# Moving the down-projection factor combinations from the Vector engine to GpSimd, with the sign of one factor folded into the superblock's first addition

A Trainium2 kernel in raw Bass, reviewed for correctness before it was run.

## The reference

~~~python
import jax, jax.numpy as jnp
from jax import lax
import numpy as np
D_MODEL = 2048
BATCH = 1
SEQ = 512
DEPTH = 1
DEC_BATCH = 1
DEC_SEQ = 64
PAST_LEN = 512
CHUNK = 64
HEAD_DIM = 128
D_A = D_MODEL // 2
N_BLOCKS_A = D_A // HEAD_DIM
H_B = D_MODEL // 4 // HEAD_DIM
H_C = D_MODEL // 4 // HEAD_DIM
D_B = H_B * HEAD_DIM
D_C = H_C * HEAD_DIM
D_MIX = D_A + D_B + D_C
CONV_W = 4
LRU_C = 8.0
N_PREV_CHUNKS = 8
BAND = N_PREV_CHUNKS * CHUNK
REL_CLIP = 256
N_REL = 2 * REL_CLIP + 1
D_FF = 4 * D_MODEL
D_IN = 2 * D_A + 3 * D_B + 3 * D_C + H_C
SPLITS = (D_A, 2 * D_A, 2 * D_A + D_B, 2 * D_A + 2 * D_B, 2 * D_A + 3 * D_B,
          2 * D_A + 3 * D_B + D_C, 2 * D_A + 3 * D_B + 2 * D_C, 2 * D_A + 3 * D_B + 3 * D_C)
ALPHA = (2 * DEPTH) ** 0.25
BETA = (8 * DEPTH) ** -0.25
Q_BLOCK = 128
SCALE = HEAD_DIM ** -0.5
LN_EPS = 1e-5
NEG = -1e30
kernel_name = "hybrid_streaming_encoder_step"
def _layer_norm(x, g, b):
    xf = x.astype(jnp.float32)
    mu = jnp.mean(xf, -1, keepdims=True)
    var = jnp.mean(jnp.square(xf - mu), -1, keepdims=True)
    return ((xf - mu) * lax.rsqrt(var + LN_EPS) * g + b).astype(x.dtype)
def _rms_norm(x, g):
    xf = x.astype(jnp.float32)
    return (xf * lax.rsqrt(jnp.mean(xf * xf, -1, keepdims=True) + LN_EPS) * g).astype(x.dtype)
def _project(x, w_in, b_forget):
    B, T = x.shape[:2]
    a_x, a_g, bq, bk, bv, cq, ck, cv, cf = jnp.split(jnp.einsum('btd,de->bte', x, w_in), SPLITS, axis=-1)
    heads = lambda t, n: t.reshape(B, T, n, HEAD_DIM)
    logf = jax.nn.log_sigmoid((cf + b_forget).astype(jnp.float32))
    return (a_x, a_g, heads(bq, H_B), heads(bk, H_B), heads(bv, H_B),
            heads(cq, H_C), heads(ck, H_C), heads(cv, H_C), logf)
def _lin_combine(c1, c2):
    a1, b1 = c1
    a2, b2 = c2
    return a1 * a2, a2 * b1 + b2
def _rglru(xa, conv_buf, h0, w_conv, b_conv, w_ra, b_ra, w_rx, b_rx, lam, reset_first):
    B, T, _ = xa.shape
    xe = jnp.concatenate([conv_buf.astype(xa.dtype), xa], axis=1)
    xc = b_conv + sum(w_conv[j] * xe[:, j:j + T] for j in range(CONV_W))
    xb = xc.reshape(B, T, N_BLOCKS_A, HEAD_DIM)
    r = jax.nn.sigmoid(jnp.einsum('btnd,nde->btne', xb, w_ra).reshape(B, T, D_A) + b_ra)
    i = jax.nn.sigmoid(jnp.einsum('btnd,nde->btne', xb, w_rx).reshape(B, T, D_A) + b_rx)
    log_a = -LRU_C * r.astype(jnp.float32) * jax.nn.softplus(-lam.astype(jnp.float32))
    a = jnp.exp(log_a)
    mult = jnp.sqrt(-jnp.expm1(2.0 * log_a))
    if reset_first:
        mult = mult.at[:, 0].set(1.0)
    u = mult * (i * xc).astype(jnp.float32)
    u = u.at[:, 0].add(a[:, 0] * h0.astype(jnp.float32))
    _, h = lax.associative_scan(_lin_combine, (a, u), axis=1)
    return h, xe[:, -(CONV_W - 1):], h[:, -1]
def _rel_bias(table, dist):
    return table[:, jnp.clip(dist, -REL_CLIP, REL_CLIP) + REL_CLIP].astype(jnp.float32)
def _band_prompt(q, k, v, rel_table):
    B, S = q.shape[:2]
    nc = S // CHUNK
    nk = (N_PREV_CHUNKS + 1) * CHUNK
    qc = q.reshape(B, nc, CHUNK, H_B, HEAD_DIM)
    pad = jnp.zeros((B, N_PREV_CHUNKS, CHUNK, H_B, HEAD_DIM), k.dtype)
    kp = jnp.concatenate([pad, k.reshape(B, nc, CHUNK, H_B, HEAD_DIM)], axis=1)
    vp = jnp.concatenate([pad, v.reshape(B, nc, CHUNK, H_B, HEAD_DIM)], axis=1)
    kband = jnp.concatenate([kp[:, j:j + nc] for j in range(N_PREV_CHUNKS + 1)], axis=2)
    vband = jnp.concatenate([vp[:, j:j + nc] for j in range(N_PREV_CHUNKS + 1)], axis=2)
    qi = jnp.arange(CHUNK)[:, None]
    km = jnp.arange(nk)[None, :]
    bias = _rel_bias(rel_table, BAND + qi - km)
    valid = (jnp.arange(nc)[:, None] * CHUNK - BAND + jnp.arange(nk)[None, :]) >= 0
    s = jnp.einsum('bnqhd,bnkhd->bnhqk', qc, kband).astype(jnp.float32) * SCALE + bias[None, None]
    s = jnp.where(valid[None, :, None, None, :], s, NEG)
    p = jax.nn.softmax(s, axis=-1).astype(v.dtype)
    o = jnp.einsum('bnhqk,bnkhd->bnqhd', p, vband)
    return o.reshape(B, S, D_B)
def _band_sample(q, k_new, v_new, k_cache, v_cache, rel_table):
    B, T = q.shape[:2]
    n_c = k_cache.shape[1]
    k = jnp.concatenate([k_cache.astype(k_new.dtype), k_new], axis=1)
    v = jnp.concatenate([v_cache.astype(v_new.dtype), v_new], axis=1)
    pos_k = jnp.concatenate([jnp.arange(n_c) - n_c, jnp.arange(T)])
    bias = _rel_bias(rel_table, jnp.arange(T)[:, None] - pos_k[None, :])
    s = jnp.einsum('bqhd,bkhd->bhqk', q, k).astype(jnp.float32) * SCALE + bias[None]
    p = jax.nn.softmax(s, axis=-1).astype(v.dtype)
    return jnp.einsum('bhqk,bkhd->bqhd', p, v).reshape(B, T, D_C)
def _fox_attend(q, fq, tq, k, v, fk, tk):
    s = jnp.einsum('bqhd,bkhd->bhqk', q, k).astype(jnp.float32) * SCALE
    s = s + (jnp.swapaxes(fq, 1, 2)[..., :, None] - jnp.swapaxes(fk, 1, 2)[..., None, :])
    s = jnp.where(tk[None, :] <= tq[:, None], s, NEG)
    p = jax.nn.softmax(s, axis=-1).astype(v.dtype)
    return jnp.einsum('bhqk,bkhd->bqhd', p, v)
def _fox_prompt(q, k, v, logf):
    B, S = q.shape[:2]
    F = jnp.cumsum(logf.astype(jnp.float32), axis=1)
    nb = S // Q_BLOCK
    qb = q.reshape(B, nb, Q_BLOCK, H_C, HEAD_DIM).transpose(1, 0, 2, 3, 4)
    fb = F.reshape(B, nb, Q_BLOCK, H_C).transpose(1, 0, 2, 3)
    tq = jnp.arange(S).reshape(nb, Q_BLOCK)
    tk = jnp.arange(S)
    o = lax.map(lambda blk: _fox_attend(blk[0], blk[1], blk[2], k, v, F, tk), (qb, fb, tq))
    return o.transpose(1, 0, 2, 3, 4).reshape(B, S, D_C)
def _fox_sample(q, k_new, v_new, logf_new, k_cache, v_cache, logf_cache):
    B, T = q.shape[:2]
    P = k_cache.shape[1]
    k = jnp.concatenate([k_cache.astype(k_new.dtype), k_new], axis=1)
    v = jnp.concatenate([v_cache.astype(v_new.dtype), v_new], axis=1)
    F = jnp.cumsum(jnp.concatenate([logf_cache.astype(jnp.float32), logf_new], axis=1), axis=1)
    o = _fox_attend(q, F[:, P:], P + jnp.arange(T), k, v, F, jnp.arange(P + T))
    return o.reshape(B, T, D_C)
def _finish_layer(x, y_a, y_b, y_c, g_mix, w_out, ln1_g, ln1_b, w_up, w_down, ln2_g, ln2_b):
    y = jnp.concatenate([_rms_norm(y_a, g_mix[:D_A]),
                         _rms_norm(y_b, g_mix[D_A:D_A + D_B]),
                         _rms_norm(y_c, g_mix[D_A + D_B:])], axis=-1)
    x = _layer_norm(ALPHA * x + jnp.einsum('btm,md->btd', y, w_out), ln1_g, ln1_b)
    hdn = jnp.square(jax.nn.relu(jnp.einsum('btd,df->btf', x, w_up)))
    return _layer_norm(ALPHA * x + jnp.einsum('btf,fd->btd', hdn, w_down), ln2_g, ln2_b)
def setup_inputs(seed: int = 0) -> dict:
    key = jax.random.key(seed)
    ks = jax.random.split(key, 32)
    f32 = jnp.float32
    nrm = lambda k, shape, s: jax.random.normal(k, shape, f32) * s
    band_rows = min(BAND, PAST_LEN)
    u = jax.random.uniform(ks[15], (DEPTH, D_A), f32, minval=0.9, maxval=0.999)
    a_base = u ** (1.0 / LRU_C)
    lru_lambda = jnp.log(a_base) - jnp.log1p(-a_base)
    return {
        "x_prompt": nrm(ks[0], (BATCH, SEQ, D_MODEL), 1.0),
        "x_sample": nrm(ks[1], (DEC_BATCH, DEC_SEQ, D_MODEL), 1.0),
        "state_conv": nrm(ks[2], (DEPTH, DEC_BATCH, CONV_W - 1, D_A), 1.0),
        "state_lru": nrm(ks[3], (DEPTH, DEC_BATCH, D_A), 0.5),
        "cache_band_k": nrm(ks[4], (DEPTH, DEC_BATCH, band_rows, H_B, HEAD_DIM), 1.0),
        "cache_band_v": nrm(ks[5], (DEPTH, DEC_BATCH, band_rows, H_B, HEAD_DIM), 1.0),
        "cache_fox_k": nrm(ks[6], (DEPTH, DEC_BATCH, PAST_LEN, H_C, HEAD_DIM), 1.0),
        "cache_fox_v": nrm(ks[7], (DEPTH, DEC_BATCH, PAST_LEN, H_C, HEAD_DIM), 1.0),
        "cache_fox_logf": jax.nn.log_sigmoid(nrm(ks[8], (DEPTH, DEC_BATCH, PAST_LEN, H_C), 1.0) + 4.0),
        "w_in": nrm(ks[9], (DEPTH, D_MODEL, D_IN), D_MODEL ** -0.5),
        "w_conv": nrm(ks[10], (DEPTH, CONV_W, D_A), CONV_W ** -0.5),
        "b_conv": nrm(ks[11], (DEPTH, D_A), 0.02),
        "w_rg_a": nrm(ks[12], (DEPTH, N_BLOCKS_A, HEAD_DIM, HEAD_DIM), HEAD_DIM ** -0.5),
        "b_rg_a": nrm(ks[13], (DEPTH, D_A), 0.02),
        "w_rg_x": nrm(ks[14], (DEPTH, N_BLOCKS_A, HEAD_DIM, HEAD_DIM), HEAD_DIM ** -0.5),
        "b_rg_x": nrm(ks[16], (DEPTH, D_A), 0.02),
        "lru_lambda": lru_lambda,
        "rel_bias": nrm(ks[17], (DEPTH, H_B, N_REL), 0.2),
        "b_forget": jax.random.uniform(ks[18], (DEPTH, H_C), f32, minval=2.0, maxval=6.0),
        "g_mix": 1.0 + nrm(ks[19], (DEPTH, D_MIX), 0.02),
        "w_out": nrm(ks[20], (DEPTH, D_MIX, D_MODEL), BETA * D_MIX ** -0.5),
        "ln1_g": 1.0 + nrm(ks[21], (DEPTH, D_MODEL), 0.02),
        "ln1_b": nrm(ks[22], (DEPTH, D_MODEL), 0.02),
        "w_up": nrm(ks[23], (DEPTH, D_MODEL, D_FF), D_MODEL ** -0.5),
        "w_down": nrm(ks[24], (DEPTH, D_FF, D_MODEL), BETA * D_FF ** -0.5),
        "ln2_g": 1.0 + nrm(ks[25], (DEPTH, D_MODEL), 0.02),
        "ln2_b": nrm(ks[26], (DEPTH, D_MODEL), 0.02),
    }
def reference(x_prompt, x_sample, state_conv, state_lru, cache_band_k, cache_band_v,
              cache_fox_k, cache_fox_v, cache_fox_logf, w_in, w_conv, b_conv, w_rg_a, b_rg_a,
              w_rg_x, b_rg_x, lru_lambda, rel_bias, b_forget, g_mix, w_out, ln1_g, ln1_b,
              w_up, w_down, ln2_g, ln2_b):
    xp, xs = x_prompt, x_sample
    Bp, S = xp.shape[:2]
    n_band_p = min(BAND, S)
    p_conv, p_lru, p_bk, p_bv, p_fk, p_fv, p_fl = [], [], [], [], [], [], []
    s_conv, s_lru, s_bk, s_bv, s_fk, s_fv, s_fl = [], [], [], [], [], [], []
    for l in range(DEPTH):
        lru_w = (w_conv[l], b_conv[l], w_rg_a[l], b_rg_a[l], w_rg_x[l], b_rg_x[l], lru_lambda[l])
        out_w = (g_mix[l], w_out[l], ln1_g[l], ln1_b[l], w_up[l], w_down[l], ln2_g[l], ln2_b[l])
        a_x, a_g, bq, bk, bv, cq, ck, cv, logf = _project(xp, w_in[l], b_forget[l])
        h, buf, h_last = _rglru(a_x, jnp.zeros((Bp, CONV_W - 1, D_A), xp.dtype),
                                jnp.zeros((Bp, D_A), jnp.float32), *lru_w, reset_first=True)
        y_a = h.astype(xp.dtype) * jax.nn.gelu(a_g)
        y_b = _band_prompt(bq, bk, bv, rel_bias[l])
        y_c = _fox_prompt(cq, ck, cv, logf)
        xp = _finish_layer(xp, y_a, y_b, y_c, *out_w)
        p_conv.append(buf)
        p_lru.append(h_last)
        p_bk.append(bk[:, S - n_band_p:])
        p_bv.append(bv[:, S - n_band_p:])
        p_fk.append(ck)
        p_fv.append(cv)
        p_fl.append(logf)
        a_x, a_g, bq, bk, bv, cq, ck, cv, logf = _project(xs, w_in[l], b_forget[l])
        h, buf, h_last = _rglru(a_x, state_conv[l], state_lru[l], *lru_w, reset_first=False)
        y_a = h.astype(xs.dtype) * jax.nn.gelu(a_g)
        y_b = _band_sample(bq, bk, bv, cache_band_k[l], cache_band_v[l], rel_bias[l])
        y_c = _fox_sample(cq, ck, cv, logf, cache_fox_k[l], cache_fox_v[l], cache_fox_logf[l])
        xs = _finish_layer(xs, y_a, y_b, y_c, *out_w)
        s_conv.append(buf)
        s_lru.append(h_last)
        s_bk.append(bk)
        s_bv.append(bv)
        s_fk.append(ck)
        s_fv.append(cv)
        s_fl.append(logf)
    st = lambda xs_list: jnp.stack(xs_list, axis=0)
    return (xp, xs,
            st(p_conv), st(p_lru), st(p_bk), st(p_bv), st(p_fk), st(p_fv), st(p_fl),
            st(s_conv), st(s_lru), st(s_bk), st(s_bv), st(s_fk), st(s_fv), st(s_fl))
_drawn_inputs = setup_inputs
def setup_inputs(seed=0):
    import zlib
    import numpy as np
    out = dict(_drawn_inputs(seed))
    spreads = {}
    factors = {'cache_fox_logf': 3.941,
     'b_rg_a': 8.0,
     'b_rg_x': 7.335,
     'g_mix': 6.185,
     'ln1_b': 2.686,
     'ln2_g': 2.724,
     'ln2_b': 2.899}
    for name, (base, spread) in spreads.items():
        noise = np.random.default_rng([zlib.crc32(name.encode()), seed]).standard_normal(out[name].shape)
        drawn = base * np.exp(spread * noise) if base else spread * noise
        out[name] = __import__('jax').numpy.asarray(drawn.astype(out[name].dtype))
    for name, factor in factors.items():
        out[name] = (out[name] * factor).astype(out[name].dtype)
    return out
~~~

## The kernel before

This version passed the check below.

Parts that the change does not touch are left out, as marked.

~~~python
import concourse.bass as bass
from concourse import mybir
from contextlib import ExitStack
F32, F32R = mybir.dt.float32, mybir.dt.float32r
ALU, ACT, AX = mybir.AluOpType, mybir.ActivationFunctionType, mybir.AxisListType
D, SEQ, DEC, PAST, HD, DA, DFF = 2048, 512, 64, 512, 128, 1024, 8192
TOK, HALF = SEQ + DEC, (SEQ + DEC) // 2
KT = D // 128
NA = DA // 128
NH = 4
CONV = 4
NREL, CLIP = 513, 256
D_IN = 2 * DA + 6 * NH * HD + NH
F_COL = D_IN - NH
ALPHA, SCALE, EPS, NEG = 2.0 ** 0.25, HD ** -0.5, 1e-5, -1e30
GELU0 = 0.7978845608028654
GELU1 = GELU0 * 0.044715
F_SPLIT = 384
UK, UC = 8, 256
G_A = 0
G_B = G_A + 8
G_O1 = G_B + 12
# ... lines 23 to 25 left out
G_S = G_1B + 40
N_SUPER, N_BLOCK = 3, 4
U_SUPER = 7 * N_BLOCK
G_D = G_S + N_SUPER * U_SUPER // 2
F_PLAIN, FT = 2 * N_SUPER, 8
G_D7 = G_D + 4
N_O2, N_1A, N_1B, N_S, N_D, N_D7 = 2 * G_O2, 2 * G_1A, 2 * G_1B, 2 * G_S, 2 * G_D, 2 * G_D7
N_SB = 16
N_ALL = N_SB + N_SUPER * N_BLOCK
P_A = ((1, 0), (0, 0), (0, 1), (0, 2), (0, 3), (1, 1), (1, 2), (1, 3))
N_DEEP = 20
LOADS_1A = N_DEEP // 4 + (2 * N_SB - N_DEEP) // 2
LOADS_S = G_1A + LOADS_1A
LOADS_D = LOADS_S + 3 * N_SUPER
C_O1 = G_O1
C_O2 = C_O1 + 8
SHIFT = (8, -8)
BLK = UK * HALF
TT = 5
LAST = ((256, TOK, (2, 3, 4)), (0, 256, (0, 1)))
N_LAST = 16
XW = 584
CW = 580
S_AT = SEQ + CONV - 1
S_LEN = [128, 256, 384, SEQ, PAST + DEC]
S_OFF = [0, 128, 384, 768, 1280]
S_ALL = sum(S_LEN)
BW = 640
REV = BW - 1 - CLIP
EW = 768
def encoder_step(nc, x_prompt, x_sample, state_conv, state_lru, band_k, band_v, fox_k, fox_v, fox_logf,
# ... lines 57 to 61 left out
    with ctx:
        def sb(name, shape, dt=F32):
            return ctx.enter_context(nc.sbuf_tensor(name, shape, dt))
        def sem(name):
            return ctx.enter_context(nc.semaphore(name))
        class Region:
            def __init__(self):
                self.stack = ExitStack()
            def sb(self, name, shape, dt=F32):
                return self.stack.enter_context(nc.sbuf_tensor(name, shape, dt))
            def close(self):
                self.stack.close()
        RAW = [sb(f"raw{s}", [128, UK, UC]) for s in range(2)]
        WH = [sb(f"w_hi{s}", [128, UK, UC], F32R) for s in range(2)]
        WL = [sb(f"w_lo{s}", [128, UK, UC], F32R) for s in range(2)]
# ... lines 77 to 83 left out
        LROW = sb("last_rows", [64, 128])
# ... lines 85 to 87 left out
        LFT = sb("logf_rows", [128, 5, NH])
        FQ = sb("f_rows", [128, 5, NH])
        MV = sb("row_mean_var", [128, TT, 2])
        RST = sb("row_rstd", [128, TT])
        sb("align_64_bytes", [128, 24])
        GM, L1G, L1B = (VT1[:, 16 * i:16 * i + 16] for i in range(3))
        WC, BC = VT1[:, 48:80], VT1[:, 80:88]
        H0, SC = VT2[:, 16:24], VT2[:, 24:48]
        r = Region()
        M = r.sb("band_bias", [128, NH, BW])
        r.close()
        r = Region()
        BF = r.sb("fox_bias", [128, S_ALL])
# ... lines 101 to 105 left out
        VV = [r.sb(f"v_tile{q}", [128, 2, HALF]) for q in range(2)]
        CQ = [r.sb(f"c_tile{q}", [128, 2, HALF]) for q in range(2)]
        ST = r.sb("row_stats", [128, TT, 8, 6])
# ... lines 109 to 111 left out
        XL = r.sb("x_lo", [128, KT, TOK], F32R)
# ... lines 113 to 120 left out
        ROW_S = r.sb("y_rows_s", [DEC, D])
        GR, BR = r.sb("ln2_g_rows", [128, D]), r.sb("ln2_b_rows", [128, D])
        r.close()
        R = sb("resid", [128, KT, TOK])
        r = Region()
        XH = r.sb("x_hi", [128, KT, TOK], F32R)
        r.close()
        r = Region()
        YH = r.sb("y_hi", [128, KT, TOK], F32R)
        r.close()
        r = Region()
        SQ = [r.sb(f"ln1_sq{p}", [128, UK, HALF]) for p in range(2)]
# ... lines 133 to 141 left out
        H_EVEN = [r.sb(f"h_{p}_even", [128, FT, TOK], F32R) for p in ("hi", "lo")]
# ... lines 143 to 145 left out
        HR_EVEN = r.sb("h_even", [128, FT, TOK])
        r.close()
        r = Region()
        ROWS = r.sb("y_rows", [128, 4, D])
# ... lines 150 to 152 left out
        S = r.sb("scores", [128, S_ALL])
        PT = r.sb("probs_t", [128, 4, SEQ])
        PTS = r.sb("probs_t_s", [128, 5, DEC])
# ... lines 156 to 158 left out
        XROW = r.sb("x_rows", [128, 4, D])
        VR1 = r.sb("vec_rows1", [96, 128])
        VR2 = r.sb("vec_rows2", [48, 128])
        CFL = r.sb("cache_logf", [128, 4, NH])
        r.close()
        r = Region()
        YF = r.sb("y_f32", [128, KT, TOK])
        r.close()
        r = Region()
        YL = r.sb("y_lo", [128, KT, TOK], F32R)
# ... lines 169 to 171 left out
        STG = r.sb("stage", [128, 2, TOK])
        GI = r.sb("gelu_in", [128, TOK])
        TH = r.sb("gelu_tanh", [128, TOK])
        GG = r.sb("gelu_gg", [128, TOK])
        FP = r.sb("f_cum_prompt", [NH, TOK])
        FS = r.sb("f_cum_sample", [NH, PAST + DEC])
        SSA = r.sb("ss_a", [128, TOK])
        r.close()
        r = Region()
        NS = r.sb("ln1_sum", [128, HALF])
        ND, RS = (r.sb(n, [128, HALF]) for n in ("ln1_sd", "ln1_rstd"))
# ... lines 183 to 192 left out
        RAWX = [r.sb(f"raw_extra{s}", [128, UK, UC]) for s in range(2)]
        r.close()
        ACC = sb("acc", [128, KT, TOK])
        r = Region()
        XROWS = r.sb("x_rows_s", [DEC, D])
        REL = r.sb("rel_table", [NH, NREL])
        EXT = r.sb("rel_reversed", [NH, EW])
        r.sb("x_lo_gap", [128, NA * XW - D - NREL - EW])
        ZT, ZA, ZB, ZC = (r.sb(n, [NH, TOK]) for n in ("z", "za", "zb", "zc"))
        CL = r.sb("cache_logf_t", [NH, PAST])
        LZ = r.sb("lz", [128, 4, NA])
        FRAW = r.sb("w_forget", [128, KT, NH])
        FW = r.sb("w_forget_split", [128, 2 * NH * KT + 128], F32R)
# ... lines 206 to 209 left out
        XA = r.sb("conv_in", [128, NA, XW])
        XC, TR, TI, AA, T1, UX, HS = (r.sb(n, [128, CW]) for n in ("xc", "tr", "ti", "a", "t1", "u", "h"))
        WRA, WRX = (r.sb(n, [128, HD]) for n in ("w_ra", "w_rx"))
        r.close()
        r = Region()
        QF, KF, VF = ([r.sb(f"{n}{i}", [128, TOK]) for i in range(2)] for n in "qkv")
        KC = r.sb("kc", [128, 4, HD])
        VC = [r.sb(f"vc{i}", [128, 4, HD]) for i in range(2)]
        FB = r.sb("f_all", [128, SEQ + PAST + DEC])
        KCT = r.sb("kct", [128, PAST])
        VT, KTM = ([r.sb(f"{n}t{i}", [128, 5, HD]) for i in range(2)] for n in "vk")
# ... lines 221 to 232 left out
        H_ODD = [r.sb(f"h_{p}_odd", [128, FT, TOK], F32R) for p in ("hi", "lo")]
# ... lines 234 to 236 left out
        HR_ODD = r.sb("h_odd", [128, FT, TOK])
        r.close()
        sb("region_h", [128, KT * TOK])
        PS = ctx.enter_context(nc.psum_tensor("psum", [128, 8, 512], F32))
        PSF = PS[:, :, :].rearrange("p b c -> p (b c)")
        F4 = [E4[:, UK:KT, HALF:TOK], E4[:, UK:KT, 0:HALF]]
        HB, HR = [H_EVEN, H_ODD], [HR_EVEN, HR_ODD]
# ... lines 244 to 246 left out
        HSD = nc.dram_tensor("h_scratch", [DFF // 128, 128, TOK], F32).ap()
        VS = nc.dram_tensor("v_scratch", [N_ALL, 128, 2, HALF], F32).ap()
        YD = nc.dram_tensor("down_scratch", [KT, 128, TOK], F32).ap()
        XS = nc.dram_tensor("x1_scratch", [KT, 128, TOK], F32).ap()
        QS = nc.dram_tensor("qkv_scratch", [6 * NH, 128, TOK], F32).ap()
        EXD = nc.dram_tensor("rel_reversed_dram", [NH, EW], F32).ap()
        FD = nc.dram_tensor("f_dram", [NH, SEQ + PAST + DEC], F32).ap()
        REP = nc.dram_tensor("rel_repeated", [NH, 128, EW], F32).ap()
# ... lines 255 to 428 left out
        def _(sp):
# ... lines 430 to 488 left out
            def load_1b(it, q):
# ... lines 490 to 496 left out
                sp.wait_ge(v_out[1 - q], it * 16 + 16)
                sp.dma_start(VV[1 - q][:, :, :], v_rows(g + 1)).then_inc(v_in[1 - q], 16)
                sp.wait_ge(lo_done, unit_1b(g, 4) + 3)
                sp.dma_start(S11[q][:, :, :], up_unit(0, 1, g + 1)).then_inc(a01_in, 16)
# ... lines 501 to 503 left out
            def load_h_next(su):
                sp.wait_ge(unit_done, phase_a(su - 1) + 7 + 3 if su else N_1B)
                sp.dma_start(HB10[:, :, :], h_factor(1, 0, su)).then_inc(part_in[3], 16)
            def load_a(su, g, n):
                def weights(a):
# ... lines 509 to 511 left out
                A = phase_a(su)
                sp.wait_ge(sig, 4 * g + 3)
                weights(0)
                sp.wait_ge(unit_done, n + 1 + 3)
                sp.dma_start(HE1[:, :, :], h_factor(0, 0, su)).then_inc(part_in[0], 16)
                sp.wait_ge(unit_done, n + 2 + 3)
                sp.dma_start(HE7[:, :, :], h_factor(1, 1, su)).then_inc(part_in[2], 16)
                sp.wait_ge(lo_done, n + 4 + 3)
                weights(1)
                weights(2)
                sp.dma_start(HB01[:, :, :], h_factor(0, 1, su)).then_inc(part_in[1], 16)
                weights(3)
                sp.wait_ge(lo_done, A + 3)
                weights(4)
                sp.wait_ge(unit_done, n + 4 + 3)
                sp.dma_start(HB10_E, h_factor(1, 0, su)).then_inc(part_in[3], 16)
                sp.wait_ge(lo_done, A + 1 + 3)
                weights(5)
# ... lines 530 to 541 left out
            def load_v(su, b):
# ... lines 543 to 545 left out
                sp.wait_ge(out, stored)
                sp.dma_start(VV[b % 2][:, :, :], v_rows(g)).then_inc(v_in[b % 2], 16)
            def load_b(su, b):
                q = b % 2
# ... lines 550 to 588 left out
            for p in range(4):
                sp.dma_start(ACC[:, 4 * p:4 * p + 4, :], XS[4 * p:4 * p + 4, :, :].rearrange("k p c -> p k c")).then_inc(part_in[p], 16)
            load_down(G_D + 1, 0, 1)
            load_h(1, 1)
            sp.wait_ge(unit_done, N_D + 2)
            for b in range(N_BLOCK):
                sp.wait_ge(*v_free(N_SUPER - 1, b + 2))
                for i in range(2):
                    sp.wait_ge(*c_free(i, N_SUPER - 1, b + 1))
                sp.dma_start(R[:, 4 * b:4 * b + 4, :], YD[4 * b:4 * b + 4, :, :].rearrange("k p c -> p k c")).then_inc(part_in[b], 16)
            with sp.Fori(2, 4) as j:
                load_down(j + G_D, 0, j)
# ... lines 601 to 613 left out
        def _(act):
# ... lines 615 to 812 left out
            def hi_1a(a):
                buf, landed, count = raw_1a(a)
                act.wait_ge(landed, count)
                act.wait_ge(unit_done, N_1A + a + 1)
                act.activation(WH[a % 2][:, :, :], buf[:, :, :], ACT.Copy).then_inc(hi_done, 1)
# ... lines 818 to 848 left out
            def snapshot(it, q):
# ... lines 850 to 853 left out
                act.wait_ge(p1_m0, g + 1)
                act.activation(VV[q][:, 0, :], PS[:, 0, 0:HALF], ACT.Copy).then_inc(snap, 1)
                act.wait_ge(unit_done, g * 2 + (N_1A + 3))
                act.activation(VV[q][:, 1, :], PS[:, 1, 0:HALF], ACT.Copy).then_inc(snap, 1)
                act.wait_ge(snap, g * 2 + 2)
                act.dma_start(v_rows(g), VV[q][:, :, :]).then_inc(va_out[q], 16)
            for g in range(N_SB):
                it, q = divmod(g, 2)
# ... lines 862 to 867 left out
                elif g == 9:
                    act.wait_ge(combo, 1)
                    factor_hi(F5, X1["b00"])
                elif g == 10:
                    factor_hi(F3, X1["b11"])
                elif g == 13:
                    act.wait_ge(combo, 4)
                    act.wait_ge(f_lo, 5)
                    factor_hi(F4, X1["b10"])
                snapshot(it, q)
# ... lines 878 to 887 left out
                elif g == 9:
                    act.wait_ge(combo, 2)
                    factor_hi(F7, X1["b01"])
                elif g == 11:
                    act.wait_ge(combo, 3)
                    factor_hi(F6, X1["b00"])
                if g + 1 < N_SB:
# ... lines 895 to 905 left out
            def hi_a(su, a):
                buf, landed, count = raw_a(su, a)
                act.wait_ge(landed, count)
                act.wait_ge(unit_done, phase_a(su) + a + 1)
                act.activation(WH[a % 2][:, :, :], buf[:, :, :], ACT.Copy).then_inc(hi_done, 1)
            def f2_hi(su):
                act.wait_ge(part_in[3], 16 * (2 * su + 1))
                factor_hi(F2, HB10[:, :, :])
            def superblock(g, n, q, up=True, f2=None, then=None):
                hi_1b(n + 2, q, S10[q], g * 4 + 3)
                hi_1b(n + 3, 1 - q, SIG2, g * 4 + 4)
                hi_1b(n + 4, q, S11[q], g * 4 + 1)
                if isinstance(then, int):
                    act.wait_ge(lo_done, n + 3 + 3)
                    act.wait_ge(part_in[0], 16 * (then + 1))
                    factor_hi(F1, HE1[:, :, :])
                if up:
                    act.wait_ge(post, g * 6 + 9)
                    squared(CQ[1], -1.0)
                    act.dma_start(h_rows(1, g)[:, :, HALF:TOK], CQ[1][:, :, :]).then_inc(c_out[1], 16)
# ... lines 926 to 929 left out
                else:
                    hi_a(then, 0)
                    act.wait_ge(part_in[2], 16 * (then + 1))
                    act.wait_ge(unit_done, n + 3 + 3)
                    factor_hi(F3, HE7[:, :, :])
                if f2 is not None:
                    f2_hi(f2)
                if up:
                    act.wait_ge(post, g * 6 + 11)
                    squared(CQ[0], 1.0)
                    act.dma_start(h_rows(0, g)[:, :, HALF:TOK], CQ[0][:, :, :]).then_inc(c_out[0], 16)
# ... lines 941 to 949 left out
                if up:
                    act.wait_ge(post, g * 6 + 12)
                    squared(VV[q], -1.0)
                    act.dma_start(h_rows(1, g)[:, :, 0:HALF], VV[q][:, :, :]).then_inc(v_out[q], 16)
            hi_1b(N_1B + 1, 1, S10[1], 1)
            finish_c00(N_SB // 2 - 1, 1)
# ... lines 956 to 964 left out
            def first_products(su):
                A = phase_a(su)
                g, _ = sb_down(su, 0)
                for a in range(8):
# ... lines 969 to 978 left out
                    if a == 1:
                        act.wait_ge(combo, 4 * su + 5)
                        factor_hi(F7, HE7[:, :, :])
                    elif a == 2:
                        act.wait_ge(combo, 4 * su + 6)
                        factor_hi(F6, HE6[:, :, :])
                    elif a == 3:
                        act.wait_ge(combo, 4 * su + 7)
                        factor_hi(F5, HE1[:, :, :])
                    elif a == 4:
                        act.wait_ge(combo, 4 * su + 8)
                        factor_hi(F4, HE4)
                hi_1b(A + 9, 1, S10[1], 4 * g + 1)
# ... lines 992 to 1030 left out
        def _(dve):
# ... lines 1032 to 1038 left out
            def x_lo(k):
                dve.wait_ge(xh_done, k + 1)
                at = 1024 * (2 + k % 2)
                dve.tensor_tensor(XL[:, k, 0:TOK], PSF[:, at:at + TOK], XH[:, k, :].bitcast(F32),
                                  ALU.subtract).then_inc(xl_done, 1)
            for k in range(2):
                x_lo(k)
# ... lines 1046 to 1056 left out
            dve.wait_ge(wf_hi, 1)
            dve.tensor_tensor(WF8[:, :, NH:2 * NH], FRAW[:, :, :], WF8[:, :, 0:NH].bitcast(F32), ALU.subtract).then_inc(wf_lo, 1)
            lo(dve, 1, 0)
            dve.wait_ge(vec_done, 2)
# ... lines 1061 to 1129 left out
            for k in range(KT):
                dve.wait_ge(r_alpha, k + 1)
                dve.scalar_tensor_tensor(R[:, k, 0:TOK], XH[:, k, :].bitcast(F32), ALPHA, R[:, k, 0:TOK], ALU.mult, ALU.add).then_inc(r_init, 1)
                if 0 <= k - 2 < NA:
                    dve.wait_ge(yh_done, k - 1)
                    dve.tensor_tensor(YL[:, k - 2, :], YF[:, k - 2, :], YH[:, k - 2, :].bitcast(F32), ALU.subtract).then_inc(y_ready, 1)
            dve.wait_ge(r_init, KT)
            dve.wait_ge(m_done, 1)
            def head(q, it, par):
# ... lines 1139 to 1141 left out
                def score(i):
# ... lines 1143 to 1151 left out
                    chain(dve.scalar_tensor_tensor(tile_s(i, n), src, SCALE, bias, ALU.mult, ALU.add))
                    dve.tensor_reduce(small[0:n, i, 0:1], tile_s(i, n), AX.X, ALU.max, negate=True).then_inc(mx, 1)
                def normalise(i):
                    n = DEC if i == 4 else 128
# ... lines 1156 to 1158 left out
                def project(m):
                    G, C = it + (G_O1 + 2 * q), it * 2 + (C_O1 + 4 * q + par)
# ... lines 1161 to 1187 left out
            def y_lo(k):
                dve.wait_ge(yh_done, k + 1)
                dve.tensor_tensor(YL[:, k, :], YF[:, k, :], YH[:, k, :].bitcast(F32), ALU.subtract).then_inc(y_ready, 1)
            for k in range(NA, KT):
                q, n = (k - NA) // NH, (Q0, Q1)[(k - NA) // NH]
# ... lines 1193 to 1229 left out
            def factor_lo(F, src, n):
                dve.wait_ge(f_hi, n)
                dve.tensor_tensor(F[1][:, :, :], src, F[0][:, :, :].bitcast(F32), ALU.subtract).then_inc(f_lo, 1)
            for p in range(2):
                dve.wait_ge(kv_out[p], 64 * 5)
# ... lines 1235 to 1247 left out
            def lo_1b(n, par, src):
                dve.wait_ge(hi_done, n + 2)
                dve.tensor_tensor(WL[par][:, :, :], src[:, :, :], WH[par][:, :, :].bitcast(F32), ALU.subtract).then_inc(lo_done, 1)
            def lo_1a(a):
                buf, _, _ = raw_1a(a)
                dve.wait_ge(hi_done, N_1A + a + 2)
                dve.tensor_tensor(WL[a % 2][:, :, :], buf[:, :, :], WH[a % 2][:, :, :].bitcast(F32), ALU.subtract).then_inc(lo_done, 1)
            for v in range(16):
                add_out(v, 0)
# ... lines 1257 to 1291 left out
            for a in range(2 * N_SB):
# ... lines 1293 to 1297 left out
                if a % 2:
                    dve.wait_ge(unit_done, N_1A + a + 3)
                    dve.wait_ge(snap, a + 1)
                    dve.wait_ge(ca_out[g % 2], g // 2 * 16 + 16)
                    dve.tensor_tensor(CQ[g % 2][:, :, :], PS[:, 2:4, 0:HALF], VV[g % 2][:, :, :], ALU.add).then_inc(c00_add, 1)
                if a < 2 * N_SB - 2:
                    lo_1a(a + 2)
# ... lines 1305 to 1328 left out
                elif a == 17:
                    dve.wait_ge(x1_done, 2 * KT)
                    dve.wait_ge(xs_out, 32)
                    dve.tensor_tensor(X1["b00"], X1["b00"], X1["b01"], ALU.subtract).then_inc(combo, 1)
                    dve.wait_ge(combo, 1)
                elif a == 18:
                    dve.tensor_tensor(X1["b01"], X1["b11"], X1["b01"], ALU.subtract).then_inc(combo, 1)
                    dve.wait_ge(combo, 2)
                elif a == 19:
                    factor_lo(F5, X1["b00"], 3)
# ... lines 1339 to 1342 left out
                elif a == 22:
                    dve.wait_ge(f_lo, 3)
                    dve.scalar_tensor_tensor(X1["b00"], X1["b00"], -1.0, X1["b11"], ALU.mult, ALU.subtract).then_inc(combo, 1)
                    dve.wait_ge(combo, 3)
                elif a == 24:
                    factor_lo(F6, X1["b00"], 6)
                elif a == 25:
                    dve.scalar_tensor_tensor(X1["b10"], X1["b00"], -1.0, X1["b10"], ALU.mult, ALU.subtract).then_inc(combo, 1)
                    dve.wait_ge(combo, 4)
                elif a == 27:
                    factor_lo(F4, X1["b10"], 7)
            def h_remainder(c, par, p):
                dve.wait_ge(h_hi, c * 4 + (p + 1))
                t = slice(2 * p, 2 * p + 2)
                dve.tensor_tensor(HB[par][1][:, t, :], HR[par][:, t, :], HB[par][0][:, t, :].bitcast(F32),
                                  ALU.subtract).then_inc(h_ready, 1)
            def lo_a(su, a):
                buf, _, _ = raw_a(su, a)
                dve.wait_ge(hi_done, phase_a(su) + a + 2)
                dve.tensor_tensor(WL[a % 2][:, :, :], buf[:, :, :], WH[a % 2][:, :, :].bitcast(F32), ALU.subtract).then_inc(lo_done, 1)
            def factor_rest(F, raw, n):
                dve.wait_ge(f_hi, n)
                dve.tensor_tensor(F[1][:, :, :], raw[:, :, :], F[0][:, :, :].bitcast(F32), ALU.subtract).then_inc(f_lo, 1)
            def superblock(g, n, q, v_count, c_wait, up=True, f2=None, then=None):
                dve.wait_ge(unit_done, n + 3)
                dve.wait_ge(v_in[q], v_count)
                dve.tensor_tensor(VV[q][:, :, :], PS[:, 0:2, 0:HALF], VV[q][:, :, :], ALU.add).then_inc(post, 1)
                dve.wait_ge(lo_done, n + 3)
                sigma4(g, q)
                lo_1b(n + 2, q, S10[q])
                dve.wait_ge(unit_done, n + 1 + 3)
                dve.wait_ge(post, g * 6 + 7)
                dve.wait_ge(*c_wait[0])
                dve.tensor_tensor(CQ[0][:, :, :], PS[:, 2:4, 0:HALF], VV[q][:, :, :], ALU.add).then_inc(post, 1)
                dve.wait_ge(sig, g * 4 + 4)
                lo_1b(n + 3, 1 - q, SIG2)
                if then is None:
                    dve.wait_ge(lo_done, n + 2 + 3)
                    sigma1(g + 1, 1 - q)
                dve.wait_ge(unit_done, n + 2 + 3)
                dve.wait_ge(post, g * 6 + 8)
                dve.wait_ge(*c_wait[1])
                if up:
                    dve.tensor_tensor(CQ[1][:, :, :], PS[:, 4:6, 0:HALF], CQ[0][:, :, :], ALU.add).then_inc(post, 1)
                else:
                    dve.scalar_tensor_tensor(CQ[1][:, :, :], PS[:, 4:6, 0:HALF], -1.0, CQ[0][:, :, :], ALU.mult, ALU.subtract).then_inc(post, 1)
                dve.tensor_tensor(VV[q][:, :, :], PS[:, 4:6, 0:HALF], VV[q][:, :, :], ALU.add).then_inc(post, 1)
                if then is None:
                    dve.wait_ge(lo_done, n + 3 + 3)
                    sigma2(g + 1, 1 - q)
                lo_1b(n + 4, q, S11[q])
                dve.wait_ge(unit_done, n + 3 + 3)
                dve.wait_ge(post, g * 6 + 9)
                dve.tensor_tensor(CQ[0][:, :, :], PS[:, 6:8, 0:HALF], CQ[0][:, :, :], ALU.add).then_inc(post, 1)
                if then is None:
                    dve.wait_ge(sig, g * 4 + 6)
# ... lines 1399 to 1408 left out
                dve.wait_ge(unit_done, n + 4 + 3)
                dve.wait_ge(post, g * 6 + 10)
                if up:
                    dve.tensor_tensor(VV[q][:, :, :], PS[:, 2:4, 0:HALF], VV[q][:, :, :], ALU.add).then_inc(post, 1)
                else:
                    dve.scalar_tensor_tensor(VV[q][:, :, :], PS[:, 2:4, 0:HALF], -1.0, VV[q][:, :, :], ALU.mult, ALU.subtract).then_inc(post, 1)
                if then is None:
                    sigma3(g + 1, 1 - q)
                    lo_1b(n + 6, q, S10[q])
                elif then == "plain":
                    lo(dve, G_D, 1)
                else:
                    lo_a(then, 1)
                    factor_rest(F3, HE7, 7 * then + 10)
            dve.wait_ge(sig, 2)
            lo_1b(N_1B, 0, SIG2)
            sigma3(0, 0)
            lo_1b(N_1B + 1, 1, S10[1])
            for q in range(2):
                dve.wait_ge(ca_out[q], 16 * (N_SB // 2 + 1))
            def superblock_up(it, q, **kw):
                g = it * 2 + q
                superblock(g, unit_1b(g, 0), q, it * 16 + 16, [(c, g * 16 + 16) for c in c_out], **kw)
            with dve.Fori(0, N_SB // 2 - 1) as it:
                for q in range(2):
                    superblock_up(it, q)
            superblock_up(N_SB // 2 - 1, 0, f2=0)
            superblock_up(N_SB // 2 - 1, 1, then=0)
            def combine(out, a, b, count, minus=False):
                if minus:
                    dve.scalar_tensor_tensor(out, a, -1.0, b, ALU.mult, ALU.subtract).then_inc(combo, 1)
                else:
                    dve.tensor_tensor(out, a, b, ALU.subtract).then_inc(combo, 1)
                dve.wait_ge(combo, count)
            def first_products(su):
                A = phase_a(su)
                g, _ = sb_down(su, 0)
                e1, e6, e7, b01 = (t[:, :, :] for t in (HE1, HE6, HE7, HB01))
                for a in range(8):
                    if a < 6:
                        lo_a(su, a + 2)
                    if a == 0:
                        dve.wait_ge(f_lo, 7 * su + 10)
                        dve.wait_ge(part_in[1], 16 * (su + 1))
                        combine(e7, e7, b01, 4 * su + 5)
                    elif a == 1:
                        combine(e6, e7, e1, 4 * su + 6, minus=True)
                    elif a == 2:
                        combine(e1, e1, b01, 4 * su + 7)
                        factor_rest(F7, HE7, 7 * su + 11)
                    elif a == 3:
                        dve.wait_ge(part_in[3], 16 * (2 * su + 2))
                        combine(HE4, e6, HB10_E, 4 * su + 8, minus=True)
                    elif a == 4:
                        factor_rest(F6, HE6, 7 * su + 12)
                        factor_rest(F5, HE1, 7 * su + 13)
                    elif a == 5:
                        dve.wait_ge(unit_done, A + 4 + 3)
                        sigma1(g, 0)
                        sigma2(g, 0)
                    elif a == 6:
                        dve.wait_ge(sig, 4 * g + 2)
                        lo_1b(A + 8, 0, SIG2)
                        dve.wait_ge(f_hi, 7 * su + 14)
                        dve.tensor_tensor(F4[1], HE4, F4[0].bitcast(F32), ALU.subtract).then_inc(f_lo, 1)
                        sigma3(g, 0)
                    else:
                        lo_1b(A + 9, 1, S10[1])
            for su in range(N_SUPER):
                first_products(su)
                for b in range(N_BLOCK):
                    g, n = sb_down(su, b)
                    then = None if b < N_BLOCK - 1 else su + 1 if su + 1 < N_SUPER else "plain"
                    superblock(g, n, b % 2, 16 * (g // 2 + 1), [c_free(i, su, b) for i in range(2)], up=False,
                               f2=su + 1 if b == 2 and su + 1 < N_SUPER else None, then=then)
            for u in range(8):
                for m in range(2):
                    t = ACC[:, 2 * u + m, :]
                    dve.wait_ge(part_in[u // 2], 16 * ((N_SUPER if u < 6 else 2 * N_SUPER) + 2))
                    chain(dve.scalar_tensor_tensor(t, t, ALPHA, R[:, 2 * u + m, :], ALU.mult, ALU.add))
                    dve.wait_ge(*((unit_done, N_D + u + 3) if m else (d_m0, u + 1)))
                    at = halves(t)
                    dve.tensor_tensor(at, pair(m), at, ALU.add).then_inc(d_ev[m], 1)
                lo(dve, G_D + u // 2 + 1, u % 2)
                if u % 2 == 0:
                    h_remainder(1, 1, u // 2)
# ... lines 1495 to 1561 left out
        def _(pool):
# ... lines 1563 to 1642 left out
                    pool.wait_ge(mx, 5 * (h + NH - 1) + (i + 1 if h else 5))
                    chain(pool.tensor_scalar(at, src, -1.0, FQ[0:n, i, h:h + 1], ALU.mult, ALU.add))
                    pool.affine_select(out=diag, in_=diag, compare_op=ALU.is_ge, fill=NEG, base=0,
                                       pattern=[[-1, n]], channel_multiplier=1).then_inc(bf_done, 1)
            pool.wait_ge(pv_done, 10)
            for k in range(KT):
                pool.wait_ge(o_ev[k % 2], k // 2 + 1)
                if k == 0:
                    pool.tensor_copy(NS[:, :], R[:, 0, 0:HALF]).then_inc(ln_sum, 1)
                else:
                    pool.tensor_tensor(NS[:, :], NS[:, :], R[:, k, 0:HALF], ALU.add).then_inc(ln_sum, 1)
                pool.wait_ge(ln_sum, k + 1)
            for h in range(2):
                pool.wait_ge(x1_done, KT * (h + 1))
                c = slice(HALF * h, HALF * h + HALF)
                pool.dma_start(XS.rearrange("k p c -> p k c")[:, :, c], R[:, :, c]).then_inc(xs_out, 16)
            def add_rows(b, i, l, tile, out, plain=False):
                if plain:
                    pool.dma_start(y_rows(b, i, l), tile[:, :, :]).then_inc(out, 16)
                else:
                    pool.dma_start(y_rows(b, i, l), tile[:, :, :], accum_op=ALU.add).then_inc(out, 16)
            for su in range(N_SUPER):
                for a, (j, b) in enumerate(P_A):
                    pool.wait_ge(snap, 2 * N_SB + 8 * su + a + 1)
                    tile, out, _ = tile_a(su, a, 0)
                    if j == 0:
                        pool.dma_start(v_rows(sb_down(su, b)[0]), tile[:, :, :]).then_inc(out, 16)
                    if a == 1:
                        _, other, stored = tile_a(su, 0, 1)
                        pool.wait_ge(other, stored)
                    elif a >= 5:
                        _, other, stored = tile_a(su, a - 3, 3 if a == 7 else 2)
                        pool.wait_ge(other, stored)
                    add_rows(b, 0, 0, tile, out, plain=su == 0 and a in (0, 2, 3, 4))
                for b in range(N_BLOCK):
                    g, _ = sb_down(su, b)
                    for count, i, l, tile, out in ((9, 1, 1, CQ[1], cd_out[1]), (11, 0, 1, CQ[0], cd_out[0]), (12, 1, 0, VV[b % 2], vd_out[b % 2])):
                        pool.wait_ge(post, 6 * g + count)
                        add_rows(b, i, l, tile, out, plain=su == 0)
            pool.wait_ge(unit_done, 2 * G_D7 + 2)
            pool.wait_ge(d_ev[1], 9)
            pool.dma_start(GR[:, :], ln2_g.to_broadcast([128, D])).then_inc(gb_in, 16)
            pool.dma_start(BR[:, :], ln2_b.to_broadcast([128, D])).then_inc(gb_in, 16)
            pool.wait_ge(gb_in, 32)
            for n, t in enumerate(LAST[0][2]):
                pool.wait_ge(row_y, n + 1)
                dst, src = (y_prompt[128 * t:128 * t + 128, :], ROWS[:, t, :]) if t < 4 else (y_sample, ROW_S[:, :])
                pool.dma_start(dst, src).then_inc(out_rows_p, 16)
        @block.tensor
        def _(pe):
            pe.wait_ge(const_done, 3)
            def x_transposed(k):
                if k % (KT // 4) == 0:
                    pe.wait_ge(x_in[k // (KT // 4)], 80)
                if k >= 2:
                    pe.wait_ge(xl_done, k - 1)
# ... lines 1699 to 1732 left out
            def z_total():
                pe.wait_ge(z_copy, 1)
                pe.matmul(PS[0:NH, 4, 0:F_SPLIT], SUM8[:, :], Z8[:, 0:F_SPLIT], start=True, stop=True)
                pe.matmul(PS[0:NH, 5, 0:TOK - F_SPLIT], SUM8[:, :], Z8[:, F_SPLIT:TOK], start=True, stop=True).then_inc(z_sum, 1)
            group(pe, 1, [(ev[m], 2) for m in range(2)], XH, XL, after_a=z_total)
            with pe.Fori(2, 8) as i:
# ... lines 1739 to 1767 left out
            def head(q, it, par):
# ... lines 1769 to 1784 left out
                def score(i):
                    pe.matmul(PS[:, 2 + i % 2, 0:S_LEN[i]], QF[par][:, 128 * i:128 * i + 128], KF[par][:, 0:S_LEN[i]],
                              start=True, stop=True).then_inc(sc, 1)
                def probs_t(i):
                    n = DEC if i == 4 else 128
# ... lines 1790 to 1815 left out
                pe.matmul(PS[0:DEC, 4, :], QF[par][:, SEQ:TOK], KCT[:, :], start=True, stop=True)
                pe.matmul(PS[0:DEC, 5, 0:DEC], QF[par][:, SEQ:TOK], KF[par][:, SEQ:TOK], start=True, stop=True).then_inc(sc, 1)
                unit(0, 4, 8)
                probs_t(0)
# ... lines 1820 to 1829 left out
                for j in range(4):
                    pe.matmul(PS[:, 5, 0:DEC], VC[par][:, j, :], PTS[:, j, :], start=(j == 0), stop=False)
                pe.matmul(PS[:, 5, 0:DEC], VT[par][0:DEC, 4, :], PTS[0:DEC, 4, :], start=False, stop=True).then_inc(pv_done, 1)
            for q in range(2):
                with pe.Fori(0, 2) as it:
# ... lines 1835 to 1869 left out
            for v in range(16):
                h = v // 8
                Y = [t[:, UK:KT, HALF * h:HALF * h + HALF] for t in (YH, YL)]
# ... lines 1873 to 1884 left out
            def half_group(it, q):
                g = it * 2 + q
                for s, F in enumerate((F1, F2)):
                    pe.wait_ge(lo_done, g * 2 + (N_1A + s + 3))
                    if isinstance(it, int) and g == 0:
                        pe.wait_ge(f_lo, s + 1)
                    for m in range(2):
                        if isinstance(it, int) and g == 0:
# ... lines 1893 to 1909 left out
            def superblock(g, n, q, su=None, b=0):
                for j, (F, bank, before) in enumerate(((F6, 0, 1), (F5, 2, 6), (F7, 4, 4), (F3, 6, 5), (F4, 2, 8))):
                    pe.wait_ge(lo_done, n + j + 3)
                    if su is not None and b == 0:
                        pe.wait_ge(f_lo, su * 7 + (12, 13, 13, 13, 14)[j])
                        if j in (2, 3):
                            pe.wait_ge(snap, su * 8 + (2 * N_SB + 5 + j))
                    pe.wait_ge(post, g * 6 + before)
                    for m in range(2):
                        mm = half_products((q + j) % 2, m, F, bank + m)
                    mm.then_inc(unit_done, 1)
            pe.wait_ge(f_lo, 7)
            pe.wait_ge(c00_add, N_SB)
            with pe.Fori(0, N_SB // 2) as it:
                for q in range(2):
                    superblock(it * 2 + q, unit_1b(it * 2 + q, 0), q)
            def first_products(su):
                for a, (j, b) in enumerate(P_A):
                    pe.wait_ge(lo_done, su * U_SUPER + (N_S + a + 3))
                    if a < 2:
                        pe.wait_ge(f_lo, su * 7 + (8 + a))
                        pe.wait_ge(post, su * (6 * N_BLOCK) + (6 * (N_SB - 1) + 10 + a))
                    else:
                        pe.wait_ge(snap, su * 8 + (2 * N_SB + a - 1))
# ... lines 1934 to 1936 left out
            with pe.Fori(0, N_SUPER) as su:
                first_products(su)
                for b in range(N_BLOCK):
                    superblock(su * N_BLOCK + (N_SB + b), su * U_SUPER + (N_S + 8 + 5 * b), b % 2, su, b)
            pe.wait_ge(post, 6 * N_ALL + 6)
            for u in range(8):
                pe.wait_ge(lo_done, N_D + u + 3)
# ... lines 1944 to 1979 left out
_INS = ["x_prompt", "x_sample", "state_conv", "state_lru", "cache_band_k", "cache_band_v", "cache_fox_k", "cache_fox_v",
        "cache_fox_logf", "w_in", "w_conv", "b_conv", "w_rg_a", "b_rg_a", "w_rg_x", "b_rg_x", "lru_lambda", "rel_bias",
        "b_forget", "g_mix", "w_out", "ln1_g", "ln1_b", "w_up", "w_down", "ln2_g", "ln2_b"]
_IN_SHAPES = {
# ... lines 1984 to 1989 left out
_OUTS = [((SEQ, D), (1, SEQ, D)), ((DEC, D), (1, DEC, D)),
# ... lines 1991 to 1994 left out
def kernel(**inputs):
# ... lines 1996 to 2000 left out
    for name in _INS:
        a = _np.ascontiguousarray(inputs[name]).reshape(_IN_SHAPES[name])
        arrays[f"in_{name}"] = a
        args.append(nc.dram_tensor(f"in_{name}", a.shape, F32, kind="ExternalInput").ap())
    for i, (shape, _) in enumerate(_OUTS):
        args.append(nc.dram_tensor(f"out_{i}", shape, F32, kind="ExternalOutput").ap())
# ... lines 2007 to 2010 left out
~~~

## The change

In each of the three down-projection supers, four element-wise combinations build the factors of the fast block product. They ran on the Vector engine between its weight splits, and the change gives them to GpSimd, after the row stores of the same trips. GpSimd's plain `tensor_tensor` replaces the negate-and-subtract form, so `e6` becomes `e7 + e1` with the opposite sign. The superblock compensates by subtracting the first product from `VV[q]` when `up` is false.

~~~diff
--- before.py
+++ after.py
@@ -1365,9 +1365,9 @@
                 dve.tensor_tensor(F[1][:, :, :], raw[:, :, :], F[0][:, :, :].bitcast(F32), ALU.subtract).then_inc(f_lo, 1)
             def superblock(g, n, q, v_count, c_wait, up=True, f2=None, then=None):
                 dve.wait_ge(unit_done, n + 3)
                 dve.wait_ge(v_in[q], v_count)
-                dve.tensor_tensor(VV[q][:, :, :], PS[:, 0:2, 0:HALF], VV[q][:, :, :], ALU.add).then_inc(post, 1)
+                dve.tensor_tensor(VV[q][:, :, :], VV[q][:, :, :], PS[:, 0:2, 0:HALF], ALU.add if up else ALU.subtract).then_inc(post, 1)
                 dve.wait_ge(lo_done, n + 3)
                 sigma4(g, q)
                 lo_1b(n + 2, q, S10[q])
                 dve.wait_ge(unit_done, n + 1 + 3)
@@ -1433,33 +1433,16 @@
                 for q in range(2):
                     superblock_up(it, q)
             superblock_up(N_SB // 2 - 1, 0, f2=0)
             superblock_up(N_SB // 2 - 1, 1, then=0)
-            def combine(out, a, b, count, minus=False):
-                if minus:
-                    dve.scalar_tensor_tensor(out, a, -1.0, b, ALU.mult, ALU.subtract).then_inc(combo, 1)
-                else:
-                    dve.tensor_tensor(out, a, b, ALU.subtract).then_inc(combo, 1)
-                dve.wait_ge(combo, count)
             def first_products(su):
                 A = phase_a(su)
                 g, _ = sb_down(su, 0)
-                e1, e6, e7, b01 = (t[:, :, :] for t in (HE1, HE6, HE7, HB01))
                 for a in range(8):
                     if a < 6:
                         lo_a(su, a + 2)
-                    if a == 0:
-                        dve.wait_ge(f_lo, 7 * su + 10)
-                        dve.wait_ge(part_in[1], 16 * (su + 1))
-                        combine(e7, e7, b01, 4 * su + 5)
-                    elif a == 1:
-                        combine(e6, e7, e1, 4 * su + 6, minus=True)
-                    elif a == 2:
-                        combine(e1, e1, b01, 4 * su + 7)
+                    if a == 2:
                         factor_rest(F7, HE7, 7 * su + 11)
-                    elif a == 3:
-                        dve.wait_ge(part_in[3], 16 * (2 * su + 2))
-                        combine(HE4, e6, HB10_E, 4 * su + 8, minus=True)
                     elif a == 4:
                         factor_rest(F6, HE6, 7 * su + 12)
                         factor_rest(F5, HE1, 7 * su + 13)
                     elif a == 5:
@@ -1469,8 +1452,9 @@
                     elif a == 6:
                         dve.wait_ge(sig, 4 * g + 2)
                         lo_1b(A + 8, 0, SIG2)
                         dve.wait_ge(f_hi, 7 * su + 14)
+                        dve.wait_ge(combo, 4 * su + 8)
                         dve.tensor_tensor(F4[1], HE4, F4[0].bitcast(F32), ALU.subtract).then_inc(f_lo, 1)
                         sigma3(g, 0)
                     else:
                         lo_1b(A + 9, 1, S10[1])
@@ -1660,8 +1644,12 @@
                 if plain:
                     pool.dma_start(y_rows(b, i, l), tile[:, :, :]).then_inc(out, 16)
                 else:
                     pool.dma_start(y_rows(b, i, l), tile[:, :, :], accum_op=ALU.add).then_inc(out, 16)
+            def combine(out, a, b, op, count):
+                pool.tensor_tensor(out, a, b, op).then_inc(combo, 1)
+                pool.wait_ge(combo, count)
+            e1, e6, e7, b01 = (t[:, :, :] for t in (HE1, HE6, HE7, HB01))
             for su in range(N_SUPER):
                 for a, (j, b) in enumerate(P_A):
                     pool.wait_ge(snap, 2 * N_SB + 8 * su + a + 1)
                     tile, out, _ = tile_a(su, a, 0)
@@ -1673,8 +1661,19 @@
                     elif a >= 5:
                         _, other, stored = tile_a(su, a - 3, 3 if a == 7 else 2)
                         pool.wait_ge(other, stored)
                     add_rows(b, 0, 0, tile, out, plain=su == 0 and a in (0, 2, 3, 4))
+                    if a == 0:
+                        pool.wait_ge(f_lo, 7 * su + 10)
+                        pool.wait_ge(part_in[1], 16 * (su + 1))
+                        combine(e7, e7, b01, ALU.subtract, 4 * su + 5)
+                    elif a == 1:
+                        combine(e6, e7, e1, ALU.add, 4 * su + 6)
+                    elif a == 2:
+                        combine(e1, e1, b01, ALU.subtract, 4 * su + 7)
+                    elif a == 3:
+                        pool.wait_ge(part_in[3], 16 * (2 * su + 2))
+                        combine(HE4, e6, HB10_E, ALU.subtract, 4 * su + 8)
                 for b in range(N_BLOCK):
                     g, _ = sb_down(su, b)
                     for count, i, l, tile, out in ((9, 1, 1, CQ[1], cd_out[1]), (11, 0, 1, CQ[0], cd_out[0]), (12, 1, 0, VV[b % 2], vd_out[b % 2])):
                         pool.wait_ge(post, 6 * g + count)
~~~

## The check

The check is the build for the chip, then a run in the instruction-level simulator with its race detector on. The run must end, and the outputs must be finite and agree with the reference within bounds. The ways it can end:

A. it passes
B. a data race: two accesses to the same memory (SBUF, PSUM or DRAM) that nothing orders, a PSUM bank conflict among them
C. a semaphore race: a wait that different increments can meet, or an increment or clear that is not ordered with a wait and can change what the wait sees
D. deadlock or hang: instructions wait on each other for ever, whether the build finds the cycle, the simulator stops, or the run times out
E. NaN or inf turns up in an output or on the way
F. wrong values: finite, but they differ from the reference by more than the check allows
G. a read of memory that was never written or still holds another tile's data, or an access out of bounds
H. the build refuses the kernel: no space, an operand or instruction that the hardware rules do not allow, or a check of the builder such as low-precision accumulation
I. the chip stops the program with an error

## The review, before the run

**Algebra, safe.** The old code had e6 = -e7 - e1 and HE4 = -e6 - b10. The new code has e6 = e7 + e1 and HE4 = e6 - b10, so HE4 is unchanged. Only F6 flips sign. F6 feeds only unit j = 0 (bank 0), whose one consumer is now `VV - PS` for down. Up keeps its old factor and `ALU.add`.

**Operands, safe.** The changed addition has one PSUM input and one SBUF input, within the one-PSUM-tensor limit that the Trainium skill's PSUM page gives. The GpSimd operands are all SBUF, with the same shapes as before.

**`combo` counts, safe.** DVE makes increments 1 to 4 and GpSimd makes 4·su+5 to 4·su+8. GpSimd's first is behind `f_lo >= 10`, which DVE reaches after its own `combo` waits. ACT's thresholds still match.

**Deadlock, none found.** GpSimd trip a needs snapshot a. ACT takes that snapshot before it waits for the combination at trip a+1. `HB01` and `HB10_E` come from SP and do not wait for GpSimd's combinations in the lines shown.

**RAW, safe.** DVE reads HE7, HE6 and HE1 behind `f_hi` 11, 12 and 13. ACT raises these only after `combo` 5, 6 and 7. The new `dve.wait_ge(combo, 4 * su + 8)` is already implied by `f_hi >= 7 * su + 14`.

**Writes to HE7, HE6 and HE4 over old data, safe.** GpSimd's `f_lo >= 7 * su + 10` comes from DVE after `unit_done, n + 4 + 3`. PE has then finished with the old factors, and F1 and F3 have been split.

**WAR of GpSimd's reads against DVE's remainders, least trusted.** The raw buffers appear to share memory with the low halves of their factors:
- HE7 is loaded only after unit n+2, the F7 unit. HE1 is loaded only after n+1, the F5 unit.
- `h_factor(1, 0, su)` is loaded twice, as HB10 and as HB10_E. That is needed if F2's remainder overwrites HB10.
- F4's low half is `E4[:, UK:KT, 0:HALF]`, the block position of b10.
- There is little SBUF left for separate copies.

So `factor_rest(F7, HE7, ...)` probably writes over HE7, and `factor_rest(F6, HE6, ...)` over HE6.

Combination 6, which reads e7, preceded the F7 remainder. Combination 8, which reads e6, preceded the F6 remainder. Now:
- At a == 2 DVE waits for `f_hi >= 7*su+11`. That implies only `combo` 4·su+5. GpSimd's `combine(e6, e7, e1, ALU.add, 4 * su + 6)` may still be reading e7. It sits behind a snapshot, a row-store completion and a slow add; at the GPSIMD page's 2.6 cycles per element, 2304 elements take about 5 µs.
- At a == 4 DVE waits for `f_hi >= 7*su+12`, which implies only `combo` 4·su+6. `combine(HE4, e6, HB10_E, ...)`, number 4·su+8, still reads e6. The new `combo` wait stands at a == 6, after the F6 remainder has been written.

The only other path is `lo_a(su, a + 2)` through `hi_done`. ACT's `hi_a` calls are in unseen lines ahead of its `combo` waits. If ACT issues `hi_a(su, a + 2)` in trip a, as the n+2 lead in its superblock suggests, hi_a(4) precedes ACT's wait for combination 6 and hi_a(6) precedes its wait for combination 8. Neither then orders DVE behind GpSimd. A lead of one trip would close both gaps by accident.

**HB01 and HB10_E reuse.** Unseen SP loads may have relied on `lo_done` implying that DVE's combinations were finished.

**Numerics.** Negation is exact, so a correctly ordered run gives the same values.

Chances: A 23%, B 68%, C 2%, D 2%, E 0%, F 3%, G 1%, H 1%, I 0%.

Forecast: B

## The result

The version deadlocked.

~~~text
DeadlockException: Deadlock detected!
simulate(): machine quiescent with 19 timeline(s) still parked — deadlock:
  core 0 I-10593: parked on SemWait { wait: SyncWait { sync_type: semaphore, id: 105, ant_name: Some("lo_done"), wait_mode: sem_ge_reg, wait_value: None, wait_reg: Some("PE_tmp_10589") }, receive_overhead_ns: 12 }
  core 0 I-2448: parked on SemWait { wait: SyncWait { sync_type: semaphore, id: 106, ant_name: Some("unit_done"), wait_mode: sem_ge_imm, wait_value: Some(182), wait_reg: None }, receive_overhead_ns: 8 }
  core 0 I-2450: parked on DeviceAcquire { device: Engine { engine: Activation, component: WAIT_STAGE }, role: OTHER, parts: DeviceParts { mask: 65535, mode: 0 } }
  core 0 I-2452: parked on DeviceAcquire { device: Engine { engine: Activation, component: WAIT_STAGE }, role: OTHER, parts: DeviceParts { mask: 65535, mode: 0 } }
  core 0 I-2454: parked on DeviceAcquire { device: Engine { engine: Activation, component: WAIT_STAGE }, role: OTHER, parts: DeviceParts { mask: 65535, mode: 0 } }
  core 0 I-4442: parked on SemWait { wait: SyncWait { sync_type: semaphore, id: 104, ant_name: Some("hi_done"), wait_mode: sem_ge_imm, wait_value: Some(187), wait_reg: None }, receive_overhead_ns: 7 }
  core 0 I-4444: parked on DeviceAcquire { device: Engine { engine: DVE, component: WAIT_STAGE }, role: OTHER, parts: DeviceParts { mask: 65535, mode: 0 } }
  core 0 I-4446: parked on DeviceAcquire { device: Engine { engine: DVE, component: WAIT_STAGE }, role: OTHER, parts: DeviceParts { mask: 65535, mode: 0 } }
  core 0 I-4448: parked on DeviceAcquire { device: Engine { engine: DVE, component: WAIT_STAGE }, role: OTHER, parts: DeviceParts { mask: 65535, mode: 0 } }
  core 0 I-4450: parked on DeviceAcquire { device: Engine { engine: DVE, component: WAIT_STAGE }, role: OTHER, parts: DeviceParts { mask: 65535, mode: 0 } }
  core 0 I-4452: parked on DeviceAcquire { device: Engine { engine: DVE, component: WAIT_STAGE }, role: OTHER, parts: DeviceParts { mask: 65535, mode: 0 } }
  core 0 I-4454: parked on DeviceAcquire { device: Engine { engine: DVE, component: WAIT_STAGE }, role: OTHER, parts: DeviceParts { mask: 65535, mode: 0 } }
  core 0 I-4456: parked on DeviceAcquire { device: Engine { engine: DVE, component: WAIT_STAGE }, role: OTHER, parts: DeviceParts { mask: 65535, mode: 0 } }
  core 0 I-4458: parked on DeviceAcquire { device: Engine { engine: DVE, component: WAIT_STAGE }, role: OTHER, parts: DeviceParts { mask: 65535, mode: 0 } }
  core 0 I-490: parked on SemWait { wait: SyncWait
~~~

## The repair

A later version passed the same check. Against the failing version:

~~~diff
--- before.py
+++ after.py
@@ -1435,34 +1435,36 @@
             superblock_up(N_SB // 2 - 1, 0, f2=0)
             superblock_up(N_SB // 2 - 1, 1, then=0)
             def first_products(su):
                 A = phase_a(su)
                 g, _ = sb_down(su, 0)
                 for a in range(8):
                     if a < 6:
                         lo_a(su, a + 2)
                     if a == 2:
+                        dve.wait_ge(combo, 4 * su + 6)
                         factor_rest(F7, HE7, 7 * su + 11)
                     elif a == 4:
+                        dve.wait_ge(combo, 4 * su + 8)
                         factor_rest(F6, HE6, 7 * su + 12)
                         factor_rest(F5, HE1, 7 * su + 13)
                     elif a == 5:
                         dve.wait_ge(unit_done, A + 4 + 3)
                         sigma1(g, 0)
                         sigma2(g, 0)
                     elif a == 6:
                         dve.wait_ge(sig, 4 * g + 2)
                         lo_1b(A + 8, 0, SIG2)
                         dve.wait_ge(f_hi, 7 * su + 14)
                         dve.wait_ge(combo, 4 * su + 8)
                         dve.tensor_tensor(F4[1], HE4, F4[0].bitcast(F32), ALU.subtract).then_inc(f_lo, 1)
                         sigma3(g, 0)
-                    else:
+                    elif a == 7:
                         lo_1b(A + 9, 1, S10[1])
             for su in range(N_SUPER):
                 first_products(su)
                 for b in range(N_BLOCK):
                     g, n = sb_down(su, b)
                     then = None if b < N_BLOCK - 1 else su + 1 if su + 1 < N_SUPER else "plain"
                     superblock(g, n, b % 2, 16 * (g // 2 + 1), [c_free(i, su, b) for i in range(2)], up=False,
                                f2=su + 1 if b == 2 and su + 1 < N_SUPER else None, then=then)
             for u in range(8):
~~~

## Which parts matter

Each of these was run through the same check:

- only the part of the repair at lines 1444 to 1446 (from `factor_rest(F7, HE7, 7 * su + 11)`) of the failing version: deadlocked, as before
- only the part of the repair at lines 1459 to 1459 (from `else:`) of the failing version: failed with a data race ("RaceCondition: Single-core race (core 0) / WRITE(x1_e7_lo) without proper synchronization with prior op READ(h_e7) which is Pool instruction #192, but this WRITE is only synchronized with Pool instructions through #189. / Prior Instruction I-5659 :  PL TensorTensor out=[dt.float32@h_e6_set:[[2304, 128], [1, 2304]]] in=[dt.float32@h_e7_set:[[2304, 128], [1, 2304]], dt.float32@h_e1_set:[[2304, 128], [1, 2304]]] op=AluOpType.add  update:S[x1_combination]++1")

## Why

The fault is the bare `else:` at the end of the DVE `first_products` chain, whose body is `lo_1b(A + 9, 1, S10[1])`. Before the change the chain named a = 0 to 6, so `else:` meant only a = 7. The change deletes the branches for 0, 1 and 3 and leaves `else:` alone. Trips 0, 1, 3 and 7 now all run that call.

Take su = 0, trip a = 0, with A = `phase_a(0)`.

- **DVE.** In code order it does `lo_a(su, a + 2)`, the remainder of weight unit 2. It then enters `else:`, where `lo_1b` waits for `hi_done` at A + 9 + 2 = A + 11. The remainder of unit 3, `lo_a(su, 3)`, stands after this, in trip 1.
- **PE.** `pe.wait_ge(lo_done, su * U_SUPER + (N_S + a + 3))` lets it run units 0, 1 and 2. Unit 3 needs the remainder that DVE has not reached. Unit 2 leaves `unit_done` at A + 5.
- **ACT.** `hi_a(su, 5)` waits for `unit_done` at A + 5 + 1 = A + 6, which is unit 3 finished. `hi_1b(A + 9, 1, S10[1], 4 * g + 1)`, whose increment DVE wants, stands after ACT's loop over a.

So DVE waits for ACT's split of unit A + 9, ACT waits for PE's unit 3, and PE waits for DVE's remainder of unit 3. Each awaited increment lies behind its holder's own wait.

The message fits. The `hi_done` wait for 187 gives A = 176, and the Activation wait for `unit_done` at 182 is A + 6. PE is parked on `lo_done` against a register, as its `Fori` loop over su would produce. The instructions shown queued behind the `hi_done` and `unit_done` waits are on DVE and Activation.

The runs of parts decide the repair. `elif a == 7:` alone removed the deadlock, and the run then stopped on a data race: the DVE write to `x1_e7_lo` is unordered with GpSimd's read of `h_e7` in the add that forms e6. The two added `combo` waits alone deadlocked as before. The line at 1459 therefore cures the deadlock by restoring one call per super. The `combo` waits have nothing to do with the deadlock.

They cure the second fault, which the deadlock hid. `dve.wait_ge(combo, 4 * su + 6)` makes the F7 remainder wait until GpSimd's e6 addition has read e7. Earlier, DVE made that combination itself and waited on `combo` for it before it reached the remainder. `dve.wait_ge(combo, 4 * su + 8)` before `factor_rest(F6, HE6, 7 * su + 12)` does the same for the last reader of e6.

Several points are not settled. The race message names only e7, and the two `combo` waits were not run apart, so the need for the second rests on F6's low half sharing memory with `HE6`, which the printed lines do not show. ACT's wait at 182 may be `hi_a(su, 5)` or a wait before the snapshot of unit 3. Both would need unit 3, and the ACT loop lines are partly left out. The message is cut off, so the other parked timelines are unknown.

## On a chip

The chip would hang as well: each engine runs its own instruction stream and the three semaphore waits form a closed ring. That is an unsatisfiable set of semaphore waits, which the Trainium skill's page on debugging hangs names among the usual causes. The ring rests on the printed code and on the parked waits in the message.

## The review in hindsight

The step that went wrong is the conclusion "**Deadlock, none found.**" Its paragraph follows the new GpSimd code against ACT and SP, and takes DVE's loop to be unchanged apart from the removed calls. Nothing asks which branch trips 0, 1 and 3 take once their cases are gone.

The diff shows the answer: the deleted `if a == 0:`, `elif a == 1:` and `elif a == 3:`, with `else:` kept as a context line. Listing the branch for each a from 0 to 7 puts `lo_1b(A + 9, 1, S10[1])` in trip 0. Its wait, `hi_done` at A + 11, comes before the `lo_a` of units 3 to 7.

The forecast of B named a real fault. With `else:` repaired alone, the run stopped on the race the review described: the F7 remainder written over e7 while GpSimd may still be reading it. It was only not the first failure.

## What to carry to other kernels

When branches are deleted from an `if`/`elif` chain that ends in a bare `else:`, list the branch that every trip now takes, because the deleted cases fall into the `else:`. Where that body waits on a later stage of a pipeline, compare its wait value with what the other engines can reach at that trip. A deadlock can stop the run before later races show, so finding one fault does not end the search.
